# A change to a kernel

A Trainium2 kernel in raw Bass. Each change is traced through the code before it is run; then its result is given, and at the end why.

## The inputs

From the reference program:

~~~python
D_MODEL = 1024
BATCH = 1
SEQ = 256
DEPTH = 2
N_A_LAYERS = DEPTH // 2
N_B_LAYERS = DEPTH - N_A_LAYERS
D_FF = 2816
CHUNK = 128
GMLP_HALF = 2 * D_MODEL
GMLP_GROUPS = 16
GMLP_GROUP_DIM = GMLP_HALF // GMLP_GROUPS
N_HEADS = 8
QK_NOPE = 128
QK_ROPE = 64
V_DIM = 128
KV_RANK = 256
Q_RANK = 512
Q_BLOCK = 128
ROPE_THETA = 10000.0
RMS_EPS = 1e-6
LN_EPS = 1e-5
NEG_INF = -1e30
DEPTH_2 = 1
HEAD_DIM = 64
N_HEADS_FOX = 8
N_HEADS_DSA = 8
N_IDX_HEADS = 8
IDX_DIM = 64
TOPK_MAX = 256
N_BUCKETS = 32
MAX_DISTANCE = 128
EPS = 1e-6
NEG_INF_2 = -1e30
FOX_W = N_HEADS_FOX * HEAD_DIM
DSA_W = N_HEADS_DSA * HEAD_DIM
IDX_Q_W = N_IDX_HEADS * IDX_DIM
IN_SPLITS = (FOX_W, FOX_W, FOX_W, N_HEADS_FOX,
             DSA_W, HEAD_DIM, HEAD_DIM,
             IDX_Q_W, IDX_DIM, N_IDX_HEADS,
             D_MODEL, D_MODEL)
IN_WIDTH = 3 * FOX_W + N_HEADS_FOX + DSA_W + 2 * HEAD_DIM + IDX_Q_W + IDX_DIM + N_IDX_HEADS + 2 * D_MODEL
_drawn_inputs = setup_inputs
def setup_inputs(seed=0):
    out = dict(first_inputs(seed))
    for name, value in second_inputs(seed + 1).items():
        if name != "x":
            out[name + "_2"] = value
    return out
def setup_inputs(seed=0):
    import zlib
    import numpy as np
    out = dict(_drawn_inputs(seed))
    spreads = {}
    factors = {'ffn_post_g': 3.542,
     'mix_pre_g': 2.792,
     'gmlp_ln_g': 6.138,
     'gmlp_ln_b': 6.276,
     'gmlp_b_s': 4.107,
     'kv_norm_g': 4.412,
     'kv_a_norm_g': 4.65,
     'mla_q_norm_g': 8.0,
     'ffn1_norm_2': 8.0,
     'mix_norm_2': 6.732,
     'b_forget_2': 8.0,
     'fox_q_norm_2': 8.0,
     'fox_k_norm_2': 8.0,
     'dsa_q_norm_2': 8.0,
     'dsa_k_norm_2': 8.0,
     'ffn2_norm_2': 22.195,
     'rel_bias_2': 5.154}
    for name, (base, spread) in spreads.items():
        noise = np.random.default_rng([zlib.crc32(name.encode()), seed]).standard_normal(out[name].shape)
        drawn = base * np.exp(spread * noise) if base else spread * noise
        out[name] = __import__('jax').numpy.asarray(drawn.astype(out[name].dtype))
    for name, factor in factors.items():
        out[name] = (out[name] * factor).astype(out[name].dtype)
    return out
~~~

## The kernel

This version passes the check below. Parts that the changes do not touch are left out, as marked.

~~~python
import math
from contextlib import ExitStack
import numpy as np
import concourse.bass as bass
import concourse.mybir as mybir
F32 = mybir.dt.float32
F32R = mybir.dt.float32r
I32 = mybir.dt.int32
ALU = mybir.AluOpType
ACT = mybir.ActivationFunctionType
AX = mybir.AxisListType
P = 128
NB = 2
TOK = NB * P
D = 1024
KT = D // P
BANK = 512
UNIT = 1024
RAW = 5
SPLIT = 10
# ... lines 21 to 26 left out
EXP_SCALE_MLA = 192.0 ** -0.5
class Signal:
    def __init__(self, nc, ctx, name, by=1):
        self.sem = ctx.enter_context(nc.semaphore(name))
        self.by, self.n, self.at, self.known = by, 0, {}, False
    def mark(self, *events):
        self.n += self.by
        for event in events:
            self.at[event] = self.n
        return self.by
    def after(self, event):
        return self.at[event] if self.known else self.at.get(event, 1)
# ... lines 39 to 42 left out
class Banks:
    def __init__(self, nc, ctx, name, n):
        self.sems = [ctx.enter_context(nc.semaphore(f"{name}{i}_emptied")) for i in range(n)]
        self.n, self.at = [0] * n, {}
    def take(self, event, place=None):
        place = sum(self.n) % len(self.n) if place is None else place
        self.at[event] = place, self.n[place]
# ... lines 50 to 52 left out
    def sem(self, event):
        return self.sems[self.place(event)]
    def former(self, event):
        return self.at.get(event, (0, 0))[1]
    def emptied(self, event):
        return self.former(event) + 1
# ... lines 59 to 61 left out
    def then_inc(self, sem, by):
        return self
    def wait_ge(self, sem, value):
        return self
# ... lines 66 to 70 left out
EMPTIES = ("silu", "h_add", "plain_add", "gelu2", "kv_out", "ql_out", "iq_small", "head_norm", "fv", "gate")
TAKES = {"mix": "mix_u", "kT": "kT", "v": "v", "qr": "qr", "qn": "qn", "att0": "att0", "att3": "att3", "index": "index",
         "cum": "cum"}
class Step:
# ... lines 75 to 82 stand in the diff
        for j, kts in units:
            self.units.append(j)
            self.pieces.append([(kt, i, c, n, bank, source or self.source, arrival or self.arrival)
                                for i, kt in enumerate(kts) for c, n, bank in cols])
        return self
    def last_unit(self, bank):
        return [j for j, ps in zip(self.units, self.pieces) if any(p[4] == bank for p in ps)][-1]
# ... lines 90 to 96 stand in the diff
        kts = w.shape[0] // P
        per = max(1, min(UNIT // width, kts))
        wv = w.rearrange("(c p) n -> p c n", p=P)
        out = []
        for k0 in range(0, kts, per):
            k1 = min(kts, k0 + per)
            self.units.append([(wv[:, k0:k1, a:b], b - a) for a, b in ranges])
            out.append((len(self.units) - 1, list(range(k0, k1))))
        return out
    def shape(self, j):
        return self.units[j][0][0].shape[1], sum(w for _, w in self.units[j])
    def step(self, work=None):
        self.steps.append(Step(work))
        return self.steps[-1]
    def pair_free(self):
        return any(c is None or c in self.emitted for c in self.holders)
# ... lines 113 to 118 left out
    def emit(self, cue):
        if cue[0] in TAKES:
            assert self.pair_free(), cue
            self.take_pair(cue, (TAKES[cue[0]], *cue[1:]))
        self.steps[-1].cues.append(cue)
        self.emitted.add(cue)
    def seen(self, *cue):
        return lambda: cue in self.emitted
    def chain(self, b, *items):
        def run():
            for item in items:
                if isinstance(item, int):
                    for _ in range(item):
                        yield
                elif callable(item):
                    while not item():
                        yield
                else:
                    while item[0] in TAKES and not self.pair_free():
                        yield
                    self.emit(item)
        self.active.append((b, run()))
    def turn(self, b=None):
        for item in list(self.active):
            if (b is None or item[0] == b) and item in self.active:
                for _ in item[1]:
                    break
                else:
                    self.active.remove(item)
    def finish(self, b=None):
        tries = 0
        while any(b is None or item[0] == b for item in self.active):
            self.step()
            self.turn(b if tries % 16 < 15 else None)
            tries += 1
            assert tries < 2000, [c for c in self.active]
    def pump(self, limit=SPLIT):
        for _ in range(limit):
            if self.n_split < len(self.units) and (self.n_split < SPLIT or self.n_used > self.n_split - SPLIT):
                self.steps[-1].after.append(self.n_split)
                self.n_split += 1
    def need(self, j):
        while self.n_split <= j:
            assert self.n_split < SPLIT or self.n_used > self.n_split - SPLIT
# ... lines 163 to 181 stand in the diff
                    self.step()
                    self.turn()
                self.take_pair((*g.name, b), g.emptied_by(b))
            for kt, _, _, _, _, _, arrival in g.pieces[i]:
# ... lines 186 to 215 left out
def gain_plan(d):
    at, plan = 0, []
# ... lines 218 to 229 left out
def build(nc, d, out):
    ctx = ExitStack()
    with ctx:
        def sb(name, shape, dt=F32, scope=None):
            return (scope or ctx).enter_context(nc.sbuf_tensor(name, shape, dt))
        ps = ctx.enter_context(nc.psum_tensor("ps", [P, 8 * BANK], F32))
# ... lines 236 to 239 left out
        work = sb("work", [P, NB, D])
        nT = (sb("nT_hi", [P, KT, TOK], F32R), sb("nT_lo", [P, KT, TOK], F32R))
# ... lines 242 to 244 left out
        stat = sb("stat", [P, NB, 64])
# ... lines 246 to 260 left out
        turned = sb("turn", [P, NB, 2, 32], F32, setup)
# ... lines 262 to 282 left out
        cT = (sb("cT_hi", [P, 2, TOK], F32R, latents), sb("cT_lo", [P, 2, TOK], F32R, latents))
        krT = sb("krT", [P, TOK], F32, latents)
        kv_nat = sb("kv_nat", [P, NB, BANK], F32, latents)
        ffn_memory(2)
        with ExitStack() as scope:
# ... lines 288 to 297 stand in the diff
        outer = ExitStack()
        oa = (sb("x_oa_hi", [P, 4, TOK], F32R, outer), sb("x_oa_lo", [P, 4, TOK], F32R, outer))
        ob = (sb("x_ob_hi", [P, 4, TOK], F32R, outer), sb("x_ob_lo", [P, 4, TOK], F32R, outer))
        with ExitStack() as scope:
            qz = sb("x_qz", [P, 8, TOK], F32, scope)
            dqz = sb("x_dqz", [P, 8, TOK], F32, scope)
# ... lines 304 to 306 left out
            fv = sb("x_fv", [P, NB, BANK], F32, scope)
            dv = sb("x_dv", [P, NB, 64], F32, scope)
            bias2 = sb("x_bias", [P, D], F32, scope)
            x_p = sb("x_p", [P, 2, D], F32, scope)
# ... lines 311 to 330 left out
        def cols(b):
            return slice(b * P, (b + 1) * P)
# ... lines 333 to 340 left out
        pairs = Banks(nc, ctx, "pair", 3)
        tbank = Banks(nc, ctx, "tbank", 2)
# ... lines 343 to 350 left out
        unit_used, turned_out, product = signal("pe_unit"), signal("pe_transposed"), signal("pe_product")
        hi_made, tanh_made, hi_out = signal("w_hi"), signal("act_tanh"), signal("act_hi_out")
        squares, act_out, exped = signal("act_squares"), signal("act_out"), signal("act_exp")
        lo_made, chain = signal("w_lo"), signal("dve_chain")
        n_lo_made = signal("dve_nT_lo")
        means, h_added, dve_out = signal("dve_means"), signal("dve_h_added"), signal("dve_out")
        roots, zeroed, ln_made = signal("pool_roots"), signal("pool_zeroed"), signal("pool_ln")
# ... lines 358 to 361 left out
        plan = Plan()
        R = row_of
        def n_arrival(stage):
            def arrival(b, kt):
                return ("nT", stage, b, kt // 4), n_lo_made.sem, n_lo_made.after(("nT", stage, b, kt // 4))
            return arrival
        def out_of(ring, *name):
            def arrival(b, kt):
# ... lines 370 to 374 left out
        def add_chain(name, post, stage):
            def items(b):
                if post:
                    first = [("post", name, b), 1, ("h_add", name, b), 1]
                    return first + ([1, *nT_items(stage, b)] if stage else [])
                return [("plain_add", name, b), 1] + (nT_items(stage, b) if stage else [])
            return items
# ... lines 382 to 392 left out
        def ffn_groups(f, planned, post, stage_next):
            slices, down = planned
# ... lines 395 to 407 left out
        groups = {}
        f_w = [ffn_plan(0, d["ffn_w_gate"][0, 0], d["ffn_w_up"][0, 0], d["ffn_w_down"][0, 0])]
        w_gmlp = [plan.weights(d["gmlp_w_in"][0], [(c, c + BANK)]) for c in (*range(2048, 4096, BANK), *range(0, 2048, BANK))]
        w_gmlp_out = plan.weights(d["gmlp_w_out"][0], [(0, D)])
# ... lines 412 to 419 stand in the diff
        f_w.append(ffn_plan(4, d["ffn1_w_gate_2"], d["ffn1_w_up_2"], d["ffn1_w_down_2"]))
        FQ, FK, FV, FF, DQ, DK, IQ, IK, GA, GB = 0, 512, 1024, 1536, 1544, 2056, 2184, 2696, 2768, 3792
        w_in = d["w_in_2"]
        w_iq = plan.weights(w_in, [(IQ, IQ + 512)])
# ... lines 424 to 431 left out
        def pipeline(chains, also=False):
            live, waiting = [], list(chains)
            while live or waiting:
                if waiting and len(live) < 2:
                    live.append(iter(waiting.pop(0)))
                plan.step()
                for c in live[::-1]:
                    for cue in c:
                        plan.emit(cue)
                        break
                    else:
                        live.remove(c)
                plan.pump()
                if also:
                    plan.turn()
# ... lines 447 to 452 stand in the diff
        plan.emit(("nT", "f0", 0, 0))
        plan.emit(("nT", "f0", 0, 1))
        plan.emit(("measure", "f0", 0))
# ... lines 456 to 510 left out
        plan.group(g, calm=True)
        ffn_groups(1, f_w[1], d["ffn_post_g"][0, 1], "kv")
        def kv_items(b):
            return [("kv_out", b), ("nT", "f2", b, 0), 1, ("nT", "f2", b, 1), 1, ("kv_square", b), 1, ("kv_norm", b), 1, ("cT", b)]
        g = Group(("kv",), nT, n_arrival("kv"), kv_items)
# ... lines 516 to 564 stand in the diff
        ffn_groups(4, f_w[4], None, "mix")
        plan.step()
        plan.emit(("mix_loads",))
        plan.emit(("q_zero", "mix"))
# ... lines 569 to 589 left out
        for name, units in w_heads:
# ... lines 591 to 596 left out
        def o_out(stage):
            def arrival(b, kt):
# ... lines 599 to 615 left out
        plan.group(g, calm=True)
# ... lines 617 to 624 left out
        def halves(q):
            return slice(q * BANK, (q + 1) * BANK)
        def h_done(name, b, q):
            event = (*group_of_add(name).name, b)
            return (pairs.sem(event), pairs.emptied(event)) if q else (h_added.sem, h_added.after((name, b)))
# ... lines 630 to 641 stand in the diff
            def transpose(event, tiles):
                tbank.take(event)
                if tbank.former(event):
                    e.wait_ge(tbank.sem(event), tbank.former(event))
                i = 6 + tbank.place(event)
                for n, t in enumerate(tiles):
                    ins = e.transpose(bank(i, n * P, P)[0:t.shape[1], :], t, ident[0:t.shape[0], 0:t.shape[0]])
                ins.then_inc(turned_out.sem, turned_out.mark(event))
# ... lines 650 to 659 left out
            def unit(g, b, i):
# ... lines 661 to 663 left out
                two = banks_of(event)
# ... lines 665 to 667 left out
                for n, (kt, a, c, width, name, x, arrival) in enumerate(g.pieces[i]):
                    source, sem, value = arrival(b, kt)
# ... lines 670 to 675 left out
                    ins = product3(dst, (x[0][:, kt, cols(b)], x[1][:, kt, cols(b)]),
# ... lines 677 to 726 left out
            def kT_part(half_, pair):
# ... lines 728 to 733 left out
                        e.wait_ge(n_lo_made.sem, n_lo_made.after(("cT", b)))
                dst = take_pair(("kT", half_, pair))[0]
                for k in range(2):
                    c = (2 * pair + k) * 256
                    for kt in range(2):
                        ins = product3(dst[:, k * 256:(k + 1) * 256], (w[kt][0][:, 0, c:c + P], w[kt][1][:, 0, c:c + P]),
                                       (cT[0][:, kt, :], cT[1][:, kt, :]), kt == 0, kt == 1)
                ins.then_inc(product.sem, product.mark(("kT", half_, pair)))
            def v_part(half_, b):
# ... lines 743 to 745 left out
                for kt in range(2):
                    wv = [x[:, 0, :].rearrange("p (h c) -> p h c", h=4)[:, :, 128:256] for x in w[kt]]
                    ins = product3(dst, (cT[0][:, kt, cols(b)], cT[1][:, kt, cols(b)]), wv, kt == 0, kt == 1)
                events = [(j, 1) for j, _ in units] if b else []
                ins.then_inc(unit_used.sem, unit_used.mark(("v", half_, b), *events))
            def qlT_turn(b):
                e.wait_ge(dve_out.sem, dve_out.after(("ql", b)))
                transpose(("qlT", b), [q_nat[:, b, k * P:(k + 1) * P] for k in range(4)])
            def qr_part(half_, b):
# ... lines 755 to 758 left out
                if half_ == 0:
                    e.wait_ge(n_lo_made.sem, n_lo_made.after(("qlT", b)))
                dst = take_pair(("qr", half_, b))[0][:, 0:256].rearrange("p (h c) -> p h c", h=4)
                for kt in range(4):
                    wr = [x[:, 0, 0:768].rearrange("p (h c) -> p h c", h=4)[:, :, 128:192] for x in w[kt]]
                    ins = product3(dst, (qlT[0][:, kt, cols(b)], qlT[1][:, kt, cols(b)]), wr, kt == 0, kt == 3)
                ins.then_inc(product.sem, product.mark(("qr", half_, b)))
            def qn_part(half_, pair):
# ... lines 767 to 769 left out
                for k in range(2):
                    c = (2 * pair + k) * 192
                    for kt in range(4):
                        ins = product3(dst[:, k * 256:(k + 1) * 256], (w[kt][0][:, 0, c:c + P], w[kt][1][:, 0, c:c + P]),
                                       (qlT[0][:, kt, :], qlT[1][:, kt, :]), kt == 0, kt == 3)
                events = [(j, 1) for j, _ in units] if pair else []
                ins.then_inc(unit_used.sem, unit_used.mark(("qn", half_, pair), *events))
            def qr_turn(half_, b):
                e.wait_ge(pairs.sem(("qr", half_, b)), pairs.emptied(("qr", half_, b)))
# ... lines 779 to 790 stand in the diff
                        e.wait_ge(tbank.sem(("fq", k)), tbank.emptied(("fq", k)))
                        e.wait_ge(tbank.sem(("fk", k)), tbank.emptied(("fk", k)))
                        e.wait_ge(tbank.sem(("cumT", k)), tbank.emptied(("cumT", k)))
                if stage == "dsa" and (b, g) == (0, 0):
                    e.wait_ge(bias_in.sem, bias_in.all())
                    for k in range(NB):
# ... lines 797 to 809 stand in the diff
                    else:
                        e.matmul(s[:, k, :], dqz[:, h_, cols(b)], dkT[:, 0:nk], start=True, stop=False, skip_group_check=True)
                        tile = (bias1, bias2)[g][:, k * TOK:(k + 1) * TOK]
# ... lines 813 to 834 stand in the diff
                    for kb in range(b + 1):
                        if stage == "mla":
                            o, v = dst[:, k * P:(k + 1) * P], m_v[:, kb, h_ * P:(h_ + 1) * P]
                        else:
# ... lines 839 to 845 stand in the diff
                transpose(("iq", b), [nat[:, b, k * P:(k + 1) * P] for k in range(4)])
            def ikT_turn(b):
                e.wait_ge(dve_out.sem, dve_out.after(("dk", b)))
                transpose(("ikT", b), [small[:, b, 0:128], small[:, b, 128:256]])
            def index(b, q):
                event, nk = ("index", b, q), (b + 1) * P
                e.wait_ge(tbank.sem(("iq", b)), tbank.emptied(("iq", b)))
                for k in range(b + 1):
                    e.wait_ge(tbank.sem(("ikT", k)), tbank.emptied(("ikT", k)))
# ... lines 855 to 857 left out
                for k in range(4):
                    ins = e.matmul(s[:, k * nk:(k + 1) * nk], qz[:, 4 * q + k, cols(b)], ikT[:, 0:nk], start=True, stop=True,
                                   skip_group_check=True)
                ins.then_inc(product.sem, product.mark(event))
            def cum_part(b):
                e.wait_ge(dve_out.sem, dve_out.after(("lf", b)))
                i = take_pair(("cum", b))[0][:, 0:8]
                ins = e.matmul(i, upto, lf[:, b, :], start=True, stop=b == 0, skip_group_check=True)
                if b == 1:
                    ins = e.matmul(i, ones, lf[:, 0, :], start=False, stop=True, skip_group_check=True)
                ins.then_inc(product.sem, product.mark(("cum", b)))
            def cumT_part(b):
                e.wait_ge(pairs.sem(("cum", b)), pairs.emptied(("cum", b)))
# ... lines 871 to 888 left out
        def act_program(e):
# ... lines 890 to 974 left out
            def kv_square(b):
                e.wait_ge(pairs.sem(("kv", b)), pairs.emptied(("kv", b)))
                e.activation(work[:, b, 0:256], kv_nat[:, b, 0:256], ACT.Square, scale=1.0 / 16,
                             accum_out=stat[:, b, 12:13]).then_inc(squares.sem, squares.mark(("kv", b)))
            def cT_part(b):
                event = ("cT", b)
                e.wait_ge(turned_out.sem, turned_out.after(event))
                e.activation(krT[:, cols(b)], bank(6 + tbank.place(event), 256, P), ACT.Copy).then_inc(act_out.sem, act_out.mark(("krT", b)))
                gained_hi(event, next_gained(), 2, 0, b, cT)
            def kT_part(half_, pair):
                event, h0 = ("kT", half_, pair), 4 * half_ + 2 * pair
                e.wait_ge(product.sem, product.after(event))
                e.activation(kT[:, h0:h0 + 2, :], banks_of(event)[0].rearrange("p (h t) -> p h t", h=2),
                             ACT.Copy).then_inc(pairs.sem(event), 1)
            def ql_out(b):
                g = groups["ql",]
                e.wait_ge(roots.sem, roots.after(("r", "mla", b)))
                e.wait_ge(unit_used.sem, unit_used.after((g.units[-1], b)))
                e.activation(q_nat[:, b, :], banks_of(("ql", b))[0], ACT.Copy, scale=r_(b)).then_inc(pairs.sem(("ql", b)), 1)
                e.wait_ge(pairs.sem(("ql", b)), pairs.emptied(("ql", b)))
                e.activation(work[:, b, 0:BANK], q_nat[:, b, :], ACT.Square, scale=1.0,
                             accum_out=stat[:, b, 12:13]).then_inc(squares.sem, squares.mark(("ql", b)))
            def qlT_part(b):
                gained_hi(("qlT", b), next_gained(), 4, 0, b, qlT)
            def qn_part(half_, pair):
                event, h0 = ("qn", half_, pair), 4 * half_ + 2 * pair
                e.wait_ge(unit_used.sem, unit_used.after(event))
                e.activation(qT[:, h0:h0 + 2, :], banks_of(event)[0].rearrange("p (h t) -> p h t", h=2),
                             ACT.Copy).then_inc(pairs.sem(event), 1)
# ... lines 1004 to 1027 stand in the diff
            def att_out(stage, b, g, slot):
                event = ("att3", stage, b, g, slot)
                e.wait_ge(product.sem, product.after(event))
                if stage == "mla":
# ... lines 1032 to 1034 left out
            def iq_small(b):
                g = groups["first",]
                e.wait_ge(roots.sem, roots.after(("r", "mix", b)))
                e.wait_ge(unit_used.sem, unit_used.after((g.units[-1], b)))
                e.activation(nat[:, b, :], banks_of(("first", b))[0], ACT.Copy, scale=r_(b)).then_inc(act_out.sem, act_out.mark(("iq", b)))
                e.wait_ge(dve_out.sem, dve_out.after(("dk_raw", b)))
                e.activation(small[:, b, 256:320], small[:, b, 128:192], ACT.Square, scale=0.125,
                             accum_out=stat[:, b, 12:13]).then_inc(squares.sem, squares.mark(("dk", b)))
            def spread(event, dst, b, scale):
                src = bank(6 + tbank.place(event)).rearrange("p (c t) -> p c t", c=4)
                e.wait_ge(turned_out.sem, turned_out.after(event))
                e.activation(dst[0:64, 0::2, cols(b)], src[0:64, :, :], ACT.Copy, scale=scale)
                e.activation(dst[64:128, 1::2, cols(b)], src[64:128, :, :], ACT.Copy, scale=scale).then_inc(tbank.sem(event), 1)
            def iq_spread(b):
                if b == 0:
                    e.wait_ge(zeroed.sem, zeroed.after(("mix", 3)))
# ... lines 1051 to 1063 left out
            def index(b, q):
                event, nk = ("index", b, q), (b + 1) * P
# ... lines 1066 to 1082 left out
                        e.wait_ge(product.sem, product.after(("index", 1, 1)))
# ... lines 1084 to 1087 left out
                e.activation(fv[:, b, :], banks_of(("fv", b))[0], ACT.Copy, scale=r_(b)).then_inc(pairs.sem(("fv", b)), 1)
# ... lines 1089 to 1114 left out
        def dve_program(e):
# ... lines 1116 to 1312 left out
            def kv_norm(b):
# ... lines 1314 to 1320 left out
                e.tensor_copy(kv_nat[:, b, 256:320], work[:, b, 256:320]).then_inc(chain.sem, chain.mark())
                e.wait_ge(chain.sem, chain.n)
                e.tensor_copy(kv_nat[:, b, 320:384], kv_nat[:, b, 256:320]).then_inc(dve_out.sem, dve_out.mark(("kr", b)))
            def cT_part(b):
                event = ("cT", b)
                e.wait_ge(act_out.sem, act_out.after(("krT", b)))
                gained_split(event, 2, row_of["kv_a_norm_g"], 0, b, cT)
            def v_part(half_, b):
                event = ("v", half_, b)
                e.wait_ge(unit_used.sem, unit_used.after(event))
# ... lines 1331 to 1333 left out
            def ql_norm(b):
                e.wait_ge(roots.sem, roots.after(("ql", b)))
                e.tensor_scalar(q_nat[:, b, :], q_nat[:, b, :], stat[:, b, 14:15], None, ALU.mult).then_inc(dve_out.sem, dve_out.mark(("ql", b)))
            def qlT_part(b):
                gained_split(("qlT", b), 4, row_of["mla_q_norm_g"], 0, b, qlT)
            def qr_part(half_, b):
                event = ("qr", half_, b)
                former = ("qrT", 0, b) if half_ else ("qlT", b)
                e.wait_ge(turned_out.sem, turned_out.after(former))
                e.wait_ge(product.sem, product.after(event))
                rotate(banks_of(event)[0][:, 0:256].rearrange("p (h c) -> p h c", h=4),
                       q_nat[:, b, 0:256].rearrange("p (h c) -> p h c", h=4), q_nat[:, b, 256:384],
# ... lines 1346 to 1355 stand in the diff
                    m_ap = mask[:, P:2 * P] if b == 0 else mask
# ... lines 1357 to 1363 stand in the diff
                    e.tensor_tensor(p, s, m4, ALU.add).then_inc(pairs.sem(event), 1)
                e.wait_ge(pairs.sem(event), pairs.emptied(event))
                e.reduce_max(mx, p, axis=AX.X).then_inc(chain.sem, chain.mark())
                e.wait_ge(chain.sem, chain.n)
                ins = e.tensor_scalar(ng, mx, -1.0, None, ALU.mult)
                if stage == "fox":
                    ins.then_inc(chain.sem, chain.mark())
                    c = cum[:, b, 4 * g:4 * g + 4]
                    e.wait_ge(chain.sem, chain.n)
                    e.tensor_tensor(mx, mx, c, ALU.add).then_inc(chain.sem, chain.mark())
                    e.wait_ge(chain.sem, chain.n)
                    ins = e.tensor_tensor(ng, c, mx, ALU.subtract)
# ... lines 1376 to 1392 stand in the diff
                if stage == "mla":
                    lo_of(event, nT, 4 * g, 4, b, pairs)
                else:
                    lo_of(event, oa if stage == "fox" else ob, 2 * g, 2, b, pairs)
            def iq_small(b):
# ... lines 1398 to 1404 left out
                e.wait_ge(unit_used.sem, unit_used.after((g.units[-1], b)))
# ... lines 1406 to 1414 left out
            def dk_part(b):
                sn = small[:, b, :]
                e.wait_ge(roots.sem, roots.after(("dk", b)))
                e.tensor_scalar(sn[:, 128:192], sn[:, 128:192], stat[:, b, 14:15], None, ALU.mult).then_inc(chain.sem, chain.mark())
# ... lines 1419 to 1458 left out
                e.wait_ge(pairs.sem(("index", b, q)), pairs.emptied(("index", b, q)))
# ... lines 1460 to 1528 left out
        def pool_program(e):
# ... lines 1530 to 1566 left out
                e.dma_start(bias_dram, biasr[:, :]).then_inc(bias_out.sem, bias_out.mark("bias"))
            def ws_load():
                e.wait_ge(unit_used.sem, unit_used.after((groups["down", 0].units[-1], 1)))
# ... lines 1570 to 1572 left out
            def ln_load(s):
                if s == 0:
                    e.wait_ge(n_lo_made.sem, n_lo_made.after(("nT", "gmlp", 1, 1)))
# ... lines 1576 to 1589 left out
                e.tensor_tensor(v, v, g_b[:, 0, :], ALU.mult).then_inc(ln_made.sem, ln_made.mark())
                settle()
                e.tensor_tensor(v, v, g_b[:, 1, :], ALU.add).then_inc(ln_made.sem, ln_made.mark((s, b)))
            def post_load_after_ln():
# ... lines 1594 to 1603 stand in the diff
                        k += 1
            def mix_loads():
                e.wait_ge(unit_used.sem, unit_used.after((groups["down", 4].units[-1], 1)))
                for g, t in ((0, bias1), (1, bias2)):
                    e.dma_start(t[:, :].rearrange("p (h s) -> p h s", h=4),
                                bass.AP(tensor=bias_dram[0].tensor, offset=4 * g * 384, ap=[[1, P], [384, 4], [1, TOK]])).then_inc(
# ... lines 1610 to 1613 left out
            def head_square(name, b):
# ... lines 1615 to 1619 left out
                e.tensor_tensor(st, st, r_(b).broadcast_to([P, 8]), ALU.mult).then_inc(roots.sem, roots.mark((name, b)))
# ... lines 1621 to 1638 left out
        def sp_program(e):
            e.dma_start(h[:, 0, :], d["x"][0, 0:P, :]).then_inc(x_in[0].sem, x_in[0].mark("x"))
            for j in range(len(plan.units)):
# ... lines 1642 to 1645 left out
                at = 0
# ... lines 1647 to 1676 left out
~~~

## The check

Each version is built for the chip and then run in the instruction-level simulator with its race detector on. The run must end, and the outputs must be finite and agree with the reference within bounds. A version can fail by a data race, a semaphore race, a deadlock, NaN or inf, wrong values, a read of memory that it has not written, or a refusal by the build. The simulator fills memory that was never written with NaN and refuses most reads of bytes that still belong to an earlier tile.

## Change 1, to the kernel above

~~~diff
--- before.py
+++ after.py
@@ -75,8 +75,9 @@
     def __init__(self, work):
         self.work, self.before, self.cues, self.after = work, [], [], []
 class Group:
-    def __init__(self, name, source, arrival, chain, lag=None):
+    def __init__(self, name, source, arrival, chain, lag=None, order=None):
         self.name, self.source, self.arrival, self.chain, self.lag = name, source, arrival, chain, lag
+        self.order = order
         self.emptied_by = lambda b: [c for c in chain(b) if isinstance(c, tuple) and c[0] in EMPTIES][0]
         self.units, self.pieces = [], []
     def add(self, units, cols, source=None, arrival=None):
@@ -90,7 +91,7 @@
 class Plan:
     def __init__(self):
         self.steps, self.active, self.emitted = [], [], set()
-        self.units, self.n_split, self.n_used = [], 0, 0
+        self.units, self.n_split, self.n_used, self.over = [], 0, 0, set()
         self.pair_of, self.holders, self.next_pair = {}, [None] * 3, 0
     def weights(self, w, ranges):
         width = sum(b - a for a, b in ranges)
@@ -163,19 +164,23 @@
             self.steps[-1].before.append(self.n_split)
             self.n_split += 1
     def used(self, units):
-        for j, _ in units:
-            assert j == self.n_used
+        self.over |= {j for j, _ in units}
+        while self.n_used in self.over:
             self.n_used += 1
     def group(self, g, calm=False):
         n = len(g.units)
         lag = n if g.lag is None else min(g.lag, n)
-        order = []
-        for i in range(n + lag):
+        order = g.order or []
+        for i in range(0 if g.order else n + lag):
             if i < n:
                 order.append((0, i))
             if i >= lag:
                 order.append((1, i - lag))
-        for b, i in order:
+        for turn in order:
+            if callable(turn):
+                turn()
+                continue
+            b, i = turn
             if i == 0:
                 self.finish(b)
                 while not self.pair_free():
@@ -288,10 +293,10 @@
             kT = sb("m_kT", [P, 8, TOK], F32, scope)
             m_v = sb("m_v", [P, NB, D], F32, scope)
             qT = sb("m_qT", [P, 8, TOK], F32, scope)
-            qrT = sb("m_qrT", [P, 8, TOK], F32, scope)
+            qrT = sb("m_qrT", [P, 4, TOK], F32, scope)
             qlT = (sb("m_ql_hi", [P, 4, TOK], F32R, scope), sb("m_ql_lo", [P, 4, TOK], F32R, scope))
             q_nat = sb("m_nat", [P, NB, BANK], F32, scope)
-            m_p = sb("m_p", [P, 2, D], F32, scope)
+            m_p = sb("m_p", [P, 3 * D], F32, scope)
         latents.close()
         ffn_memory(3)
         ffn_memory(4)
@@ -412,8 +417,8 @@
         f_w.append(ffn_plan(1, d["ffn_w_gate"][0, 1], d["ffn_w_up"][0, 1], d["ffn_w_down"][0, 1]))
         w_dkv = plan.weights(d["w_dkv"], [(0, 320)])
         f_w.append(ffn_plan(2, d["ffn_w_gate"][1, 0], d["ffn_w_up"][1, 0], d["ffn_w_down"][1, 0]))
+        w_dq = plan.weights(d["mla_w_dq"][0], [(0, BANK)])
         w_ukv = [plan.weights(d["w_ukv"], [(c, c + D)]) for c in (0, D)]
-        w_dq = plan.weights(d["mla_w_dq"][0], [(0, BANK)])
         w_uq = [plan.weights(d["mla_w_uq"][0], [(c, c + 768)]) for c in (0, 768)]
         w_o = plan.weights(d["mla_w_o"][0], [(0, D)])
         f_w.append(ffn_plan(3, d["ffn_w_gate"][1, 1], d["ffn_w_up"][1, 1], d["ffn_w_down"][1, 1]))
@@ -447,6 +452,9 @@
         att_order = ((0, 0), (0, 1), (1, 0), (1, 1))
         def att_cues(stage):
             return [[(f"att{k}", stage, b, g, n % 2) for k in range(4)] for n, (b, g) in enumerate(att_order)]
+        def att_items(stage, b, g, slot):
+            a0, a1, a2, a3 = ((f"att{k}", stage, b, g, slot) for k in range(4))
+            return [a0, 1, a1, 3 + b, a2, 1, a3]
         plan.step()
         plan.pump(3)
         plan.emit(("gain_cols", 0, n_first))
@@ -516,49 +524,48 @@
         groups["kv",] = g.add(w_dkv, [(0, 320, "C")])
         plan.group(g)
         ffn_groups(2, f_w[2], d["ffn_post_g"][1, 0], "mla")
-        plan.step()
-        plan.emit(("q_zero", "mla"))
-        for half_, units in enumerate(w_ukv):
-            plan.step()
-            plan.pump()
-            for j, _ in units:
-                plan.need(j)
-            plan.emit(("kT", half_, 0))
-            plan.emit(("kT", half_, 1))
-            for b in range(NB):
-                while ("cT", b) not in plan.emitted:
+        def fill(units, *cues):
+            def work_():
+                for cue in cues:
+                    plan.step()
+                    plan.pump()
+                    for j, _ in units:
+                        plan.need(j)
+                    while cue[0] in TAKES and not plan.pair_free():
+                        plan.step()
+                        plan.turn()
+                    plan.emit(cue)
                     plan.turn()
-                plan.emit(("v", half_, b))
-                plan.turn()
-                plan.step()
-            plan.used(units)
-        plan.pump()
+            return work_
         def ql_items(b):
             return [("ql_out", b), 1, ("ql_norm", b), 1, ("qlT", b)]
-        g = Group(("ql",), nT, n_arrival("mla"), ql_items)
+        order = [(0, i) for i in range(4)] + [fill(w_ukv[0], ("kT", 0, 0), ("kT", 0, 1))] + [(1, i) for i in range(4)]
+        g = Group(("ql",), nT, n_arrival("mla"), ql_items, order=order)
         groups["ql",] = g.add(w_dq, [(0, BANK, "Q")])
         plan.group(g)
-        plan.step()
         plan.emit(("post_load", "mla_out"))
-        plan.finish()
+        fill(w_ukv[0], ("v", 0, 0), ("v", 0, 1))()
+        plan.used(w_ukv[0])
+        fill(w_ukv[1], ("kT", 1, 0), ("kT", 1, 1), ("v", 1, 0), ("v", 1, 1))()
+        plan.used(w_ukv[1])
         for half_, units in enumerate(w_uq):
+            for b in range(NB):
+                while ("qlT", b) not in plan.emitted:
+                    plan.step()
+                    plan.turn()
+                fill(units, ("qr", half_, b))()
+            fill(units, ("qn", half_, 0), ("qn", half_, 1))()
+            plan.used(units)
+            fill([], ("qr_turn", half_, 1), ("qr_turn", half_, 0))()
+            for b in (1, 0):
+                plan.chain(2, *att_items("mla", b, half_, 2 * half_ + b))
             plan.step()
-            plan.pump()
-            for j, _ in units:
-                plan.need(j)
-            for b in range(NB):
-                plan.emit(("qr", half_, b))
-            for pair in range(2):
-                plan.emit(("qn", half_, pair))
-            for b in range(NB):
-                plan.emit(("qr_turn", half_, b))
-            plan.used(units)
-            plan.pump()
-        pipeline(att_cues("mla"))
+            plan.turn()
         def o_arrival(b, kt):
-            event = ("att3", "mla", b, kt // 4, kt // 4 % 2)
+            event = ("att3", "mla", b, kt // 4, 2 * (kt // 4) + b)
             return event, pairs.sem(event), pairs.emptied(event)
-        g = Group(("mla_out",), nT, o_arrival, add_chain("mla_out", True, "f3"), 7)
+        order = [(b, i) for i0 in (0, 4) for b in range(NB) for i in range(i0, i0 + 4)]
+        g = Group(("mla_out",), nT, o_arrival, add_chain("mla_out", True, "f3"), 4, order)
         groups["mla_out",] = g.add(w_o, [(0, BANK, "D0"), (BANK, BANK, "D1")])
         plan.group(g, calm=True)
         ffn_groups(3, f_w[3], d["ffn_post_g"][1, 1], "f4")
@@ -630,12 +637,26 @@
         def parts(j):
             a, w = plan.shape(j)
             return [t[:, j % SPLIT, 0:a * w].rearrange("p (a w) -> p a w", a=a) for t in (w_hi, w_lo)]
-        def score_tiles(event, b):
+        def score_tiles(stage, event, b):
             nk = (b + 1) * P
             p = pairs.place(event)
+            if stage == "mla":
+                return ps[:, 2 * p * BANK:(2 * p + 2) * BANK].rearrange("p (r c) -> p r c", r=2)[:, :, 0:2 * nk], nk
             return ps[:, 2 * p * BANK:2 * p * BANK + 4 * nk].rearrange("p (h k) -> p h k", h=4), nk
-        def att_p(stage, slot, nk):
-            return (m_p if stage == "mla" else x_p)[:, slot, 0:4 * nk].rearrange("p (h k) -> p h k", h=4)
+        def score_slot(stage, k):
+            return 2 * (k % 2) + k // 2 if stage == "mla" else k
+        def att_place(stage, b, slot):
+            if stage == "mla":
+                at = 3 * BANK * (slot // 2) + BANK * b
+                return m_p[:, at:at + BANK * (b + 1)]
+            return x_p[:, slot, 0:BANK * (b + 1)]
+        def att_p(stage, b, slot):
+            return att_place(stage, b, slot).rearrange("p (h k) -> p h k", h=4)
+        def att_pT(stage, b, slot):
+            return att_place(stage, b, slot).rearrange("p (n q) -> p n q", q=P)
+        def att_stat(slot, k):
+            c0 = 16 + 16 * (slot // 2) + 4 * k
+            return stat[:, slot % 2, c0:c0 + 4]
         def pair_rows(h_, k):
             return slice(64 * (h_ % 2), 64 * (h_ % 2) + 64), k // 2
         def pe_program(e):
@@ -779,12 +800,12 @@
                 transpose(("qrT", half_, b), [q_nat[:, b, k * P:(k + 1) * P] for k in range(2)])
             def att_scores(stage, b, g, slot):
                 event = ("att0", stage, b, g, slot)
-                if stage == "mla" and (b, g) == (0, 0):
-                    e.wait_ge(pairs.sem(("kT", 1, 1)), pairs.emptied(("kT", 1, 1)))
-                    e.wait_ge(pairs.sem(("qn", 1, 1)), pairs.emptied(("qn", 1, 1)))
-                    e.wait_ge(tbank.sem(("qrT", 1, 0)), tbank.emptied(("qrT", 1, 0)))
-                    e.wait_ge(tbank.sem(("qrT", 1, 1)), tbank.emptied(("qrT", 1, 1)))
-                    for k in range(NB):
+                if stage == "mla":
+                    for pair in range(2):
+                        e.wait_ge(pairs.sem(("kT", g, pair)), pairs.emptied(("kT", g, pair)))
+                        e.wait_ge(pairs.sem(("qn", g, pair)), pairs.emptied(("qn", g, pair)))
+                    e.wait_ge(tbank.sem(("qrT", g, b)), tbank.emptied(("qrT", g, b)))
+                    for k in range(b + 1):
                         e.wait_ge(act_out.sem, act_out.after(("krT", k)))
                 if stage == "fox" and (b, g) == (0, 0):
                     for k in range(NB):
@@ -797,13 +818,20 @@
                         e.wait_ge(tbank.sem(("dq", k)), tbank.emptied(("dq", k)))
                         e.wait_ge(tbank.sem(("ikT", k)), tbank.emptied(("ikT", k)))
                 take_pair(event)
-                s, nk = score_tiles(event, b)
-                for k in range(4):
+                s, nk = score_tiles(stage, event, b)
+                if stage == "mla":
+                    for c in range(2):
+                        two = [s[:, r, c * nk:(c + 1) * nk] for r in range(2)]
+                        for r in range(2):
+                            h_ = 4 * g + 2 * c + r
+                            e.matmul(two[r], qT[:, h_, cols(b)], kT[:, h_, 0:nk], start=True, stop=False, skip_group_check=True)
+                        for r in range(2):
+                            rr = slice(64 * r, 64 * r + 64)
+                            ins = e.matmul(two[r], qrT[rr, 2 * g + c, cols(b)], krT[rr, 0:nk], start=False, stop=True,
+                                           skip_group_check=True)
+                for k in range(4 if stage != "mla" else 0):
                     h_ = 4 * g + k
-                    if stage == "mla":
-                        e.matmul(s[:, k, :], qT[:, h_, cols(b)], kT[:, h_, 0:nk], start=True, stop=False, skip_group_check=True)
-                        ins = e.matmul(s[:, k, :], qrT[:, h_, cols(b)], krT[:, 0:nk], start=False, stop=True, skip_group_check=True)
-                    elif stage == "fox":
+                    if stage == "fox":
                         e.matmul(s[:, k, :], qz[:, h_, cols(b)], fkT[:, h_ // 2, 0:nk], start=True, stop=False, skip_group_check=True)
                         ins = e.matmul(s[:, k, :], ident[0:8, h_:h_ + 1].broadcast_to([8, P]), ncumT[:, 0:nk], start=False,
                                        stop=True, skip_group_check=True)
@@ -813,22 +841,20 @@
                         ins = e.matmul(s[:, k, :], flip, tile[:, TOK - nk:TOK], start=False, stop=True, skip_group_check=True)
                 ins.then_inc(product.sem, product.mark(event))
             def att_turn(stage, b, g, slot):
-                p = att_p(stage, slot, (b + 1) * P)
+                p = att_p(stage, b, slot)
                 e.wait_ge(dve_out.sem, dve_out.after(("p", stage, b, g)))
                 for kb in range(b + 1):
                     transpose(("pT", stage, b, g, kb), [p[:, k, kb * P:(kb + 1) * P] for k in range(4)])
             def att_values(stage, b, g, slot):
                 event = ("att3", stage, b, g, slot)
-                pT = work[:, slot, :].rearrange("p (n q) -> p n q", q=P)
+                pT = att_pT(stage, b, slot)
                 for kb in range(b + 1):
                     e.wait_ge(tbank.sem(("pT", stage, b, g, kb)), tbank.emptied(("pT", stage, b, g, kb)))
-                if (b, g) == (0, 0):
+                for k in range(b + 1):
                     if stage == "mla":
-                        for k in range(NB):
-                            e.wait_ge(pairs.sem(("v", 1, k)), pairs.emptied(("v", 1, k)))
+                        e.wait_ge(pairs.sem(("v", g, k)), pairs.emptied(("v", g, k)))
                     elif stage == "fox":
-                        for k in range(NB):
-                            e.wait_ge(pairs.sem(("fv", k)), pairs.emptied(("fv", k)))
+                        e.wait_ge(pairs.sem(("fv", k)), pairs.emptied(("fv", k)))
                 dst = take_pair(event)[0]
                 for k in range(4):
                     h_ = 4 * g + k
@@ -839,7 +865,7 @@
                             rr, c = pair_rows(h_, k)
                             o = dst[rr, c * P:(c + 1) * P]
                             v = fv[:, kb, h_ * 64:(h_ + 1) * 64] if stage == "fox" else dv[:, kb, :]
-                        ins = e.matmul(o, v, pT[:, 4 * kb + k, :], start=kb == 0, stop=kb == b, skip_group_check=True)
+                        ins = e.matmul(o, v, pT[:, 4 * kb + score_slot(stage, k), :], start=kb == 0, stop=kb == b, skip_group_check=True)
                 ins.then_inc(product.sem, product.mark(event))
             def iq_turn(b):
                 e.wait_ge(act_out.sem, act_out.after(("iq", b)))
@@ -1004,24 +1030,18 @@
             def qr_turn(half_, b):
                 event = ("qrT", half_, b)
                 src = bank(6 + tbank.place(event), 0, 256).rearrange("p (c t) -> p c t", c=2)
-                if half_ == 0 and b == 0:
-                    e.wait_ge(zeroed.sem, zeroed.after(("mla", 1)))
                 e.wait_ge(turned_out.sem, turned_out.after(event))
-                e.activation(qrT[0:64, 4 * half_:4 * half_ + 4:2, cols(b)], src[0:64, :, :], ACT.Copy)
-                e.activation(qrT[64:128, 4 * half_ + 1:4 * half_ + 4:2, cols(b)], src[64:128, :, :],
-                             ACT.Copy).then_inc(tbank.sem(event), 1)
+                e.activation(qrT[:, 2 * half_:2 * half_ + 2, cols(b)], src, ACT.Copy).then_inc(tbank.sem(event), 1)
             def att_exp(stage, b, g, slot):
-                p = att_p(stage, slot, (b + 1) * P)
-                c0 = 16 + 16 * slot
+                p, ng, sm = att_p(stage, b, slot), att_stat(slot, 1), att_stat(slot, 2)
                 e.wait_ge(dve_out.sem, dve_out.after(("neg", stage, b, g)))
                 for k in range(4):
-                    ins = e.activation(p[:, k, :], p[:, k, :], ACT.Exp, bias=stat[:, 0, c0 + 4 + k:c0 + 5 + k],
-                                       accum_out=stat[:, 0, c0 + 8 + k:c0 + 9 + k])
+                    ins = e.activation(p[:, k, :], p[:, k, :], ACT.Exp, bias=ng[:, k:k + 1], accum_out=sm[:, k:k + 1])
                 ins.then_inc(exped.sem, exped.mark((stage, b, g)))
             def att_turn(stage, b, g, slot):
                 if b:
                     event = ("pT", stage, b, g, 1)
-                    pT = work[:, slot, :].rearrange("p (n q) -> p n q", q=P)
+                    pT = att_pT(stage, b, slot)
                     e.wait_ge(turned_out.sem, turned_out.after(event))
                     e.activation(pT[:, 4:8, :], bank(6 + tbank.place(event)).rearrange("p (k q) -> p k q", k=4),
                                  ACT.Copy).then_inc(tbank.sem(event), 1)
@@ -1346,10 +1366,8 @@
                        b).then_inc(pairs.sem(event), 1)
             def att_max(stage, b, g, slot):
                 event = ("att0", stage, b, g, slot)
-                s, nk = score_tiles(event, b)
-                p = att_p(stage, slot, nk)
-                c0 = 16 + 16 * slot
-                mx, ng = stat[:, 0, c0:c0 + 4], stat[:, 0, c0 + 4:c0 + 8]
+                s, nk = score_tiles(stage, event, b)
+                p, mx, ng = att_p(stage, b, slot), att_stat(slot, 0), att_stat(slot, 1)
                 if stage == "dsa":
                     m_ap = sel[:, b, 0:nk]
                 else:
@@ -1357,7 +1375,10 @@
                 m4 = m_ap.unsqueeze(1).broadcast_to([P, 4, nk])
                 e.wait_ge(product.sem, product.after(event))
                 if stage == "mla":
-                    e.scalar_tensor_tensor(out=p, in0=s, scalar=EXP_SCALE_MLA, in1=m4, op0=ALU.mult, op1=ALU.add).then_inc(pairs.sem(event), 1)
+                    s = s.rearrange("p r (c k) -> p r c k", c=2)
+                    m4 = m_ap.unsqueeze(1).unsqueeze(1).broadcast_to([P, 2, 2, nk])
+                    e.scalar_tensor_tensor(out=p.rearrange("p (r c) k -> p r c k", r=2), in0=s, scalar=EXP_SCALE_MLA, in1=m4,
+                                           op0=ALU.mult, op1=ALU.add).then_inc(pairs.sem(event), 1)
                 else:
                     if stage == "dsa":
                         e.wait_ge(dve_out.sem, dve_out.after(("sel", b)))
@@ -1376,17 +1397,15 @@
                 ins.then_inc(dve_out.sem, dve_out.mark(("neg", stage, b, g)))
             def att_norm(stage, b, g, slot):
                 nk = (b + 1) * P
-                p = att_p(stage, slot, nk)
-                c0 = 16 + 16 * slot
-                sm, ri = stat[:, 0, c0 + 8:c0 + 12], stat[:, 0, c0 + 12:c0 + 16]
+                p, sm, ri = att_p(stage, b, slot), att_stat(slot, 2), att_stat(slot, 3)
                 e.wait_ge(exped.sem, exped.after((stage, b, g)))
                 e.reciprocal(ri, sm).then_inc(chain.sem, chain.mark())
                 e.wait_ge(chain.sem, chain.n)
                 e.tensor_tensor(p, p, ri.unsqueeze(2).broadcast_to([P, 4, nk]), ALU.mult).then_inc(dve_out.sem, dve_out.mark(("p", stage, b, g)))
             def att_turn(stage, b, g, slot):
                 event = ("pT", stage, b, g, 0)
-                pT = work[:, slot, :].rearrange("p (n q) -> p n q", q=P)
-                e.wait_ge(turned_out.sem, turned_out.after(event))
+                pT = att_pT(stage, b, slot)
+                e.wait_ge(turned_out.sem, turned_out.after(("pT", stage, b, g, b)))
                 e.tensor_copy(pT[:, 0:4, :], bank(6 + tbank.place(event)).rearrange("p (k q) -> p k q", k=4)).then_inc(tbank.sem(event), 1)
             def att_out(stage, b, g, slot):
                 event = ("att3", stage, b, g, slot)
@@ -1594,10 +1613,9 @@
                 e.wait_ge(ln_made.sem, ln_made.after((3, 1)))
                 e.dma_start(post_g[:, :], d["mix_post_g"][0].partition_broadcast(P)).then_inc(post_in.sem, post_in.mark("gmlp_out"))
             def q_zero(stage):
-                f = 2 if stage == "mla" else 4
-                e.wait_ge(unit_used.sem, unit_used.after((groups["down", f].units[-1], 1)))
+                e.wait_ge(unit_used.sem, unit_used.after((groups["down", 4].units[-1], 1)))
                 k = 0
-                for t in ((qrT,) if stage == "mla" else (qz, dqz)):
+                for t in (qz, dqz):
                     for x in (t[64:128, 0::2, :], t[0:64, 1::2, :]):
                         settle()
                         e.memset(x, 0.0).then_inc(zeroed.sem, zeroed.mark((stage, k)))
~~~

### Trace

1. Hunks in order.
- `Group`: gains `order`.
- `Plan`: `used` collects into the set `over`; `group` accepts callables in its order.
- Memory: `qrT` goes from 8 to 4 rows of TOK, `m_p` from [P,2,D] to [P,3*D].
- Weights: `w_dq` is listed before `w_ukv`.
- Schedule: `fill` and `att_items`; kT(0) is placed inside the ql group; attention becomes chains tagged 2; mla_out has an interleaved order.
- Tiles: MLA scores use both banks of a pair; p and pT share one place; stat columns move.
- PE: 64-row rope matmuls, per-half waits, `score_slot`.
- ACT/DVE: `qr_turn` is one copy, and `att_turn` on DVE waits for the last transpose.
- Pool: `q_zero` loses its MLA case.

2. Space. `qrT` drops from 8*256*4 = 8192 to 4096 bytes per partition. `m_p` rises from 8192 to 12288. The sum of the scope is unchanged, so the peak does not move.

3. Does the rope product still pick the right head? The transposed source has c = 0,1, rows 0-63 for the even head and 64-127 for the odd one. The old code wrote these to heads 4*half+2c and +1, with zeros elsewhere. The new copy keeps both in `qrT[:, 2*half+c]`. The PE uses `h_ = 4*g+2*c+r` with `rr = 64*r..64*r+64`. `krT` needs the key in both halves: `kv_nat[:, b, 320:384]` is copied from 256:320, and `krT` takes all 128 transposed rows. All rows are written, so losing the memset exposes no NaN.

4. Row tiles and PSUM. Rope r=0 uses array rows 0-63 and r=1 rows 64-127; the Trainium skill says different row tiles must not write one bank together. With `p (r c) -> p r c`, r=0 lies in bank 2p and r=1 in 2p+1. That pair is therefore apart. The next c starts with a full-row matmul, which needs the rows of both tiles. The increment is on the last rope matmul, and matmuls complete in program order.

5. Accumulation bits. For c=0 the order is main r0 (start), main r1 (start), rope r0, rope r1. Each bank has one open group. c=1 starts with start=True in the same bank only after c=0 is finished there; data stay, bits clear. At b=0, c spans columns 0:128 and 128:256; at b=1, 0:256 and 256:512, which fits 512.

6. Order of heads in p. DVE views s as (r, c, k) and writes p as (r c), so slot = 2r+c. Local head k = 2c+r, and `score_slot(k) = 2*(k%2)+k//2` gives 0,2,1,3 for k=0..3, matching 2r+c. Max, negation, sum and reciprocal all work by slot. `att_values` reads `pT[:, 4*kb+score_slot]` with v of `h_`. The operand has three free dimensions, one PSUM input and one SBUF input; a DVE read over two banks is allowed.

7. p and pT now overlap. For b=1, DVE's `pT[:,0:4]` covers elements 0:512, which are p slots 0 and 1 including their kb=1 halves. Could kb=1's transpose still be reading them? DVE waits for `turned_out.after(("pT", stage, b, g, b))`, the last transpose; ACT's write of 4:8 waits for kb=1. Both are covered. That longer wait cannot cycle: the two tbanks alternate, so kb=1 takes the other bank and does not need kb=0 emptied.

8. MLA places. Slots: half 0 has b=1 slot 1, b=0 slot 0; half 1 has 3 and 2. Places: slot 0 at 0:512, slot 1 at 512:1536, slot 2 at 1536:2048, slot 3 at 2048:3072 = 3*D. Nothing is reused. Stat: `stat[:, slot%2, 16:32]` or 32:48, also distinct and below 64.

9. Fox and dsa reuse x_p with two slots, and pT now lives there until att3. Does chain 2's `att_max` overwrite chain 0's pT? In `pipeline`: step 0 has c0.att0; step 1 c1.att0, c0.att1; step 2 c1.att1, c0.att2; step 3 c1.att2, c0.att3; step 4 c1.att3; step 5 c2.att0. `att_max` of c2 waits for product(att0 of c2), and the PE issued c0's value matmuls earlier; they complete first. Dsa after fox is ordered the same way. Whether unseen index code uses x_p or stat[:,1,16:32] meanwhile cannot be read from the printed lines.

10. Units. w_dq: 512 wide, 2 K-tiles per unit, 4 units; ukv: 2 per half; uq: 4 per half; w_o: 8. The ql order is (0,0..3), kT, (1,0..3): at the fill six units are open, under SPLIT = 10, so `need` holds. After (1,3) `n_used` passes the dq units, then v(0,1) closes ukv[0]. PE marks (j,1) at v with b=1 and at qn with pair=1, both before `plan.used`. No splitter waits on a later product.

11. Waits per half. `att_scores` for g waits for kT(g,0..1), qn(g,0..1), qrT(g,b) and krT up to b, exactly what nk and cols(b) read. Values wait for v(g,k), k ≤ b. For fox b=0 only fv(0) is read, and b=1 waits for both. The b=1 chain is queued after both qr_turn cues, so each event exists.

12. mla_out order (0,0..3),(1,0..3),(0,4..7),(1,4..7). Its arrival event is `2*(kt//4)+b`, and the chain passes `2*half_+b`; they agree. Two pairs are held throughout, one stays free; att0 and att3 are their own emptying cues, so attention progresses. `att_out` overwrites nT after its product, behind all ql matmuls on the PE. nT for f3 in b follows the last unit of b.

13. q_nat and removed waits. `qr_part(1,b)` on DVE waits for turned_out of ("qrT",0,b), emitted by the half-0 fill. Writes into m_* bytes over former FFN memory still follow PE products issued after all down matmuls. `q_zero` keeps ("mix",3), k running 0..3. The waits of `post_load` for mla_out are left out, yet its place after the ql group is unchanged.

14. Weighing. No printed line gives a failure. The riskiest new access is the in-place pT write over p, closed by DVE's wait for ("pT", stage, b, g, b) and, across slots, by product order on the PE. Remaining risk lies in unseen users of x_p and stat and in the group body left out. The forecast is a pass.

Verdict before the run: it passes the check (chance of passing: 77 in 100).

### Result

The version was refused by the build.

~~~text
AssertionError: scalar_tensor_tensor: in1 lowers to [[768, 128], [0, 2], [0, 2], [1, 256]], which has 3 free dimensions of more than one element; the compiler back end takes at most two besides the partition dimension (contiguous dimensions merge: slice or rearrange the operand so that they do, or issue one scalar_tensor_tensor per outer index) (the compiler back end: "ScalarTensorTensor instruction requires 2D or 3D inputs")
  line 1693, in kernel: build(nc, d, out)
  line 1682, in build: block.vector(dve_program)
  line 1545, in dve_program: phases[cue[0]](*cue[1:])
  line 1380, in att_max: e.scalar_tensor_tensor(out=p.rearrange("p (r c) k -> p r c k", r=2), in0=s, scalar=EXP_SCALE_MLA, in1=m4,
~~~

## Trying a fix

The message refuses operand `in1` of the `scalar_tensor_tensor` in `att_max`: besides the partition pair `[768, 128]` it has `[0, 2]`, `[0, 2]` and `[1, 256]`, three free dimensions where two are allowed. They come from the added `m_ap.unsqueeze(1).unsqueeze(1).broadcast_to([P, 2, 2, nk])`. The 256 is `nk` at b = 1, the block whose MLA chain is queued first. Step 6 approved three free dimensions. The split into r and c was added because at b = 0 the scores are packed at c*nk into the first 2*nk = 256 of each bank's 512 columns, so one `[P, 4, nk]` view of the scores does not exist there. A repair must give every operand two free dimensions and keep slot = 2r+c. One instruction per bank r does both, and keeps the scores in two banks. The other printed user of a mask takes `m4`, with two.

~~~diff
--- before.py
+++ after.py
@@ -1376,8 +1376,12 @@
                 e.wait_ge(product.sem, product.after(event))
                 if stage == "mla":
-                    s = s.rearrange("p r (c k) -> p r c k", c=2)
-                    m4 = m_ap.unsqueeze(1).unsqueeze(1).broadcast_to([P, 2, 2, nk])
-                    e.scalar_tensor_tensor(out=p.rearrange("p (r c) k -> p r c k", r=2), in0=s, scalar=EXP_SCALE_MLA, in1=m4,
-                                           op0=ALU.mult, op1=ALU.add).then_inc(pairs.sem(event), 1)
+                    m2 = m_ap.unsqueeze(1).broadcast_to([P, 2, nk])
+                    for r in range(2):
+                        ins = e.scalar_tensor_tensor(out=p[:, 2 * r:2 * r + 2, :], in0=s[:, r, :].rearrange("p (c k) -> p c k", c=2),
+                                                     scalar=EXP_SCALE_MLA, in1=m2, op0=ALU.mult, op1=ALU.add)
+                        if r == 0:
+                            ins.then_inc(chain.sem, chain.mark())
+                            e.wait_ge(chain.sem, chain.n)
+                    ins.then_inc(pairs.sem(event), 1)
                 else:
                     if stage == "dsa":
~~~

Each instruction now reads [P, 2, nk] from one bank, with a mask of two free dimensions, and writes slots 2r and 2r+1, so head order is kept. The pair's semaphore still rises once per event, on the second instruction, after `chain` has confirmed the first. No memory is added. The risk left is a second fault the refusal hid: the rope row tiles, the shared place of p and pT, or left-out users of `x_p` and `stat`. A pass is more likely than not. Chance of passing: 70 in 100.

The patched version passed the check.

The run confirms that two instructions with at most two free dimensions per operand pass the build and the check; the patched version was not run on a chip. The patch cures the fault and keeps the split over two banks. It gives up the single instruction. Its `chain` wait between two disjoint writes was not tested alone. "must give every operand two free dimensions" is too strict: the limit is at most two. The printed lines show no other place to mend.

## Why change 1 failed

The rule that decides the case comes from the build's message and counts dimensions after lowering, when contiguous ones have merged. The PSUM scores merge (c k) into one run, and p merges whole, but a repeated mask row cannot merge with its step-0 dimensions. Before the change the MLA branch took scores, mask and output as `[P, 4, nk]`, which kept each within the limit.

On a chip. The build refuses this version, so no program exists and nothing reaches a chip.

The trace in hindsight. Step 6 went wrong. It noted that "The operand has three free dimensions, one PSUM input and one SBUF input; a DVE read over two banks is allowed" and closed there, without asking how many free dimensions `scalar_tensor_tensor` accepts. It spoke of one operand where out, in0 and in1 each needed a count. The printed code gave a warning: the change added a second `unsqueeze(1)` to a mask that had needed one. The limit itself stands in the message, which the trace did not have. Step 14's "No printed line gives a failure." is false as well: the added `scalar_tensor_tensor` and its mask are printed, and they are what the build refuses.

Step 9's order holds: with the printed `pipeline`, a chain is admitted when fewer than two are live, and a finished chain is removed only on the step after its last cue. So c0 is removed in step 4 and c2's att0 comes in step 5, after c0's att3. The patched version leaves that order as it was.

To carry over. When a change adds a dimension to an operand of `scalar_tensor_tensor`, write out the lowered steps and counts of out, in0 and in1, and check that each keeps at most two free dimensions of more than one element; here the mask's two broadcast dimensions stayed separate and both counted.
